# A change to a kernel

A Trainium2 kernel in raw Bass. Each change is traced through the code before it is run; then its result is given, and at the end why.

## The inputs

From the reference program:

~~~python
D_MODEL = 1024
BATCH = 1
SEQ = 512
DEPTH = 1
D_MIX = D_MODEL
D_HG = D_MIX // 2
HG_HEAD_DIM = 128
HG_HEADS = D_HG // HG_HEAD_DIM
D_RG = D_MIX - D_HG
RG_BLOCKS = 8
RG_BLOCK_DIM = D_RG // RG_BLOCKS
RG_CONV_W = 4
RG_CONV_LEFT = RG_CONV_W // 2
RG_C = 8.0
D_FF = 2816
CHUNK = 64
EPS = 1e-6
N_MOD = 9
IN_COLS = 5 * D_HG + 2 * D_RG
kernel_name = "hymba_hgrn2_rglru_macaron_adaln"
~~~

The reference program's inputs, by name, type and shape:

~~~text
x: float32 [1, 512, 1024]
c: float32 [1, 1024]
w_ada: float32 [1, 1024, 9216]
b_ada: float32 [1, 9216]
ffn1_norm: float32 [1, 1024]
ffn1_w1: float32 [1, 1024, 2816]
ffn1_w3: float32 [1, 1024, 2816]
ffn1_w2: float32 [1, 2816, 1024]
mix_norm: float32 [1, 1024]
w_in: float32 [1, 1024, 3584]
hg_lb_fwd: float32 [2, 512]
hg_lb_bwd: float32 [2, 512]
hg_out_norm: float32 [1, 128]
rg_conv_w: float32 [1, 4, 512]
rg_conv_b: float32 [1, 512]
rg_wa_fwd: float32 [1, 8, 64, 64]
rg_ba_fwd: float32 [1, 512]
rg_wx_fwd: float32 [1, 8, 64, 64]
rg_bx_fwd: float32 [1, 512]
rg_lam_fwd: float32 [1, 512]
rg_wa_bwd: float32 [1, 8, 64, 64]
rg_ba_bwd: float32 [1, 512]
rg_wx_bwd: float32 [1, 8, 64, 64]
rg_bx_bwd: float32 [1, 512]
rg_lam_bwd: float32 [1, 512]
w_out: float32 [1, 1024, 1024]
ffn2_norm: float32 [1, 1024]
ffn2_w1: float32 [1, 1024, 2816]
ffn2_w3: float32 [1, 1024, 2816]
ffn2_w2: float32 [1, 2816, 1024]
final_norm: float32 [1024]
~~~

## The kernel

This version passes the check below. Parts that the changes do not touch are left out, as marked.

~~~python
from contextlib import ExitStack
import numpy as np
import concourse.bass as bass
from concourse import mybir
F32 = mybir.dt.float32
F32R = mybir.dt.float32r
U8 = mybir.dt.uint8
ALU = mybir.AluOpType
ACT = mybir.ActivationFunctionType
P = 128
T = 512
D = 1024
FF = 2816
KD = D // P
KF = FF // P
TC = T // P
HEADS = 4
RT = 4
N_MOD = 9
# ... lines 20 to 25 stand in the diff
N_Z = 28
U_OUT = U_MIX + N_Z
U_FFN2 = U_OUT + 8
N_UNITS = U_FFN2 + 3 * KF
Z_UNITS = ([("v", 0), ("v", 1)] + [("rx", i) for i in range(4)] + [("v", 2), ("v", 3)]
           + [(w, 0) for w in "qfb"] + [("g", 0), ("g", 1)] + [(w, 1) for w in "qfb"] + [("g", 2), ("g", 3)]
           + [(w, 2) for w in "qfb"] + [("gate", 0), ("gate", 1)]
# ... lines 33 to 38 stand in the diff
VEC = {}
_at = 0
for _name, _n in (("c", 8), ("b_ada", 72), ("norm0", 8), ("norm1", 8), ("norm2", 8), ("norm3", 8),
# ... lines 42 to 45 left out
def build(nc, xt, wu, wada, vecs_in, bd_in, consts_in, out):
    with ExitStack() as ctx:
        place = [nc.sbuf_base + (-nc.sbuf_base) % 64]
        def at(name, shape, dt, offset):
            n = int(np.prod(shape[1:])) * (1 if dt == U8 else 4)
            return nc.alloc_sbuf_tensor_at(name, shape, dt, offset=offset), offset + (n + 63) // 64 * 64
        def sb(name, shape, dt=F32):
            t, place[0] = at(name, shape, dt, place[0])
            return t
        def sem(name):
            return ctx.enter_context(nc.semaphore(name))
# ... lines 57 to 65 left out
        ones = sb("ones", [P, P])
# ... lines 67 to 82 left out
        ghi, off = at("ghi", [P, KF, T], F32R, off)
        glo, off = at("glo", [P, KF, T], F32R, off)
        sq, off = at("sq", [P, 4, T], F32, off)
# ... lines 86 to 91 left out
        yhi, _ = at("yhi", [P, KD, T], F32R, h_at)
        ylo, _ = at("ylo", [P, KD, T], F32R, h_at + KD * T * 4)
# ... lines 94 to 121 left out
        psum = ctx.enter_context(nc.psum_tensor("psum", [P, 8, T], F32))
        bank = [psum[:, b, :] for b in range(8)]
        modp = psum[:, 5, 0:8]
        def sums(n):
            return bank[(6, 6, 0, 6, 7)[n]][:, 0:TC]
        def rb(n):
            return bank[(7, 7, 1, 7, 7)[n]]
        vecs_loaded, x_loaded, mix_loaded = sem("vecs_loaded"), sem("x_loaded"), sem("mix_loaded")
        ada_first = [sem(f"ada_first{i}") for i in range(4)]
        ada_loaded = [sem(f"ada_loaded{i}") for i in range(4)]
        raw_loaded = [sem(f"raw_loaded{i}") for i in range(2)]
        hi_done, lo_done, unit_used = sem("hi_done"), sem("lo_done"), sem("unit_used")
        ones_set, cs_done, small_done = sem("ones_set"), sem("cs_done"), sem("small_done")
        ada_added, mod_summed, mod_ready = sem("ada_added"), sem("mod_summed"), sem("mod_ready")
        cols_ready = sem("cols_ready")
# ... lines 137 to 143 stand in the diff
        v_copied, z_evac, rxp_zero = sem("v_copied"), sem("z_evac"), sem("rxp_zero")
        conv_step, xc_ready = sem("conv_step"), sem("xc_ready")
        gates_summed, gate_evac, tanh_done, a_done = sem("gates_summed"), sem("gate_evac"), sem("tanh_done"), sem("a_done")
        a2_done, one_a2, root_done = sem("a2_done"), sem("one_a2"), sem("root_done")
        rg_step, rg_scanned = sem("rg_step"), sem("rg_scanned")
        clamped, k_done, ln_done = sem("clamped"), sem("k_done"), sem("ln_done")
        cum_step, cum_ready, tot_ready, etot_done = sem("cum_step"), sem("cum_ready"), sem("tot_ready"), sem("etot_done")
        dif_done, dec_done, qk_done, far_done = sem("dif_done"), sem("dec_done"), sem("qk_done"), sem("far_done")
        scored, blk_copied, blk_masked = sem("scored"), sem("blk_copied"), sem("blk_masked")
        pv_done, osb_done, osq_done, osum_done = sem("pv_done"), sem("osb_done"), sem("osq_done"), sem("osum_done")
        orms_done, orinv_done, odiag_done, orb_done = sem("orms_done"), sem("orinv_done"), sem("odiag_done"), sem("orb_done")
        on_step, on_done, yrg_done, yhi_done, y_ready = (sem("on_step"), sem("on_done"), sem("yrg_done"),
                                                         sem("yhi_done"), sem("y_ready"))
        def vec(name, i=0, n=1):
            return vecs[:, VEC[name] + i:VEC[name] + i + n]
        def mod(name, i=0, n=1):
            m = MODS.index(name) * KD + i
            return mods[:, m:m + n]
# ... lines 162 to 168 stand in the diff
        def evac_wait(eng, h, s):
            if s < 4:
                eng.wait_ge(blk_copied, 4 * h + s + 1)
            else:
                eng.wait_ge(blk_masked, (STEPS - 4) * h + s - 3)
        def step_before(h, s, n):
            g = STEPS * h + s - n
            return (g // STEPS, g % STEPS) if g >= 0 else None
        block = ctx.enter_context(nc.Block())
        @block.sync
        def _(sp_):
# ... lines 180 to 192 left out
            with sp_.Fori(1, N_UNITS // 2) as j:
                for s in range(2):
                    sp_.wait_ge(lo_done, 2 * j + (s - 1))
                    sp_.dma_start(raw[:, s, :], wu[bass.ds(2 * j + s, 1)].rearrange("a p n -> p (a n)")
# ... lines 197 to 201 left out
        @block.gpsimd
        def _(pool):
            def add_squares(n, part):
# ... lines 205 to 214 stand in the diff
                for k in range(8):
                    pool.wait_ge(ada_added, 8 * j + (k - 3))
                    pool.dma_start(ada[:, k % 4, :], wada[bass.ds(8 * j + k, 1)].rearrange("a p n -> p (a n)")
                                   ).then_inc(ada_loaded[k % 4], 16)
# ... lines 219 to 225 stand in the diff
            def square_a(dr, ct):
                gi = RT * dr + ct
                pool.wait_ge(a_done, gi + 1)
# ... lines 229 to 234 left out
            for h in range(HEADS):
# ... lines 236 to 239 left out
                nc.gpsimd.tensor_tensor(dif[:, 1].rearrange("p l (c t) -> p l c t", c=TC),
                                        tot[:].unsqueeze(3).broadcast_to([P, 2, TC, P]),
                                        cum[:, p].rearrange("p l (c t) -> p l c t", c=TC),
# ... lines 243 to 262 left out
        def _(act):
            def hi(j, slot):
                act.wait_ge(raw_loaded[slot], 16 * (j + 1))
                if not (isinstance(j, int) and j == 0):
                    act.wait_ge(unit_used, 2 * j + (slot - 1))
                nc.scalar.activation(whi[:, slot, :], raw[:, slot, :], ACT.Copy).then_inc(hi_done, 1)
            def hi_u(u):
                if u < N_UNITS:
                    hi(u // 2, u % 2)
            def square(n, d):
                if n == 0:
                    act.wait_ge(x_loaded, 16 * 2)
# ... lines 275 to 286 stand in the diff
                    act.wait_ge(mod_ready, 2)
                for d in range(KD):
# ... lines 289 to 291 left out
            def up_step(n, f, fp, i):
                j = (U_FFN1, U_FFN2)[n] // 2 + 2 * i + fp
                hi(j + 1, 0)
                act.wait_ge(unit_used, 2 * j + 1)
                if not (isinstance(f, int) and KF * n + f == 0):
                    act.wait_ge(gate_prod, f + KF * n)
                nc.scalar.activation(silu_sb[:], bank[fp], ACT.Silu).then_inc(silu_done, 1)
                hi(j + 1, 1)
                act.wait_ge(gate_prod, f + (KF * n + 1))
                nc.scalar.activation(ghi[:, bass.ds(f, 1), :].rearrange("p a t -> p (a t)"), g32[:],
                                     ACT.Copy).then_inc(ghi_done, 1)
            def ffn_up(n):
# ... lines 304 to 306 left out
                with act.Fori(1, KF // 2) as i:
                    for fp in range(2):
                        up_step(n, 2 * i + fp, fp, i)
            def ffn_down(n):
                norm = (1, 3)[n]
                u0 = (U_FFN1, U_FFN2)[n] + 2 * KF
                nc.scalar.preload_act_table(ACT.Sqrt)
                for half in range(2):
                    u = u0 + HALF_UNITS * half
                    hi_u(u + 2)
# ... lines 317 to 328 stand in the diff
            act.wait_ge(vecs_loaded, 32)
            nc.scalar.activation(cs[:], vec("c", 0, 8), ACT.Silu).then_inc(cs_done, 1)
# ... lines 331 to 334 left out
            for d in range(KD):
                square(0, d)
# ... lines 337 to 345 left out
            def z_bank(m):
                act.wait_ge(unit_used, U_MIX + m + 1)
                return bank[m % 2]
            def z_post(m):
                what, i = Z_UNITS[m]
                hi_u(U_MIX + m + 2)
                if what == "v":
                    if i == 3:
                        act.wait_ge(unit_used, U_MIX + m + 1)
                        for c in range(TC):
                            nc.scalar.activation(vn[:, c, :], bank[2 + c], ACT.Copy, scale=0.5).then_inc(v_copied, 1)
                    return
                src = z_bank(m)
                if what == "rx":
                    nc.scalar.activation(rxp[:, i, 2:2 + T], src, ACT.Copy).then_inc(z_evac, 1)
                elif what == "g":
                    nc.scalar.activation(sg[:, i, :], src, ACT.Tanh, scale=0.5).then_inc(z_evac, 1)
                elif what == "gate":
                    act.wait_ge(rg_scanned, RT + i + 1)
                    nc.scalar.activation(gg[:, i, :], src, ACT.Copy).then_inc(z_evac, 1)
                else:
                    if what == "q" and i >= 2:
                        act.wait_ge(qk_done, 10 * (i - 1))
                        act.wait_ge(scored, STEPS * (i - 1))
                    slot = {"f": 0, "q": 1, "b": 2}[what]
                    nc.scalar.activation(w3[:, i % 2, slot, :], src, ACT.Tanh, scale=0.5).then_inc(z_evac, 1)
# ... lines 372 to 420 left out
            def block_copy(h, s):
                act.wait_ge(scored, STEPS * h + s + 1)
# ... lines 423 to 435 left out
            def o_copy(h):
# ... lines 437 to 442 left out
                nc.scalar.activation(osb, bank[6], ACT.Copy).then_inc(osb_done, 1)
                nc.scalar.activation(osq, bank[6], ACT.Square).then_inc(osq_done, 1)
# ... lines 445 to 448 left out
            def gelu(k):
                act.wait_ge(z_evac, EVACS[zi[("gate", k)]])
                nc.scalar.activation(gg[:, k, :], gg[:, k, :], ACT.Gelu_apprx_tanh).then_inc(gelu_done, 1)
            def y_upper(k):
# ... lines 453 to 456 left out
                act.wait_ge(unit_used, U_OUT)
                src = hr[:, k, :] if k < RT else on[:, k - RT, :]
                nc.scalar.activation(yhi[:, k, :], src, ACT.Copy).then_inc(yhi_done, 1)
# ... lines 460 to 477 left out
            for r in range(HEADS):
                first = zi[("q", r + 1)] if r < 3 else None
# ... lines 480 to 486 left out
                for g, steps in enumerate(STEPS_AT[r == 3]):
# ... lines 488 to 501 left out
                    if r < 3:
# ... lines 503 to 505 left out
                        if g % 2:
                            z_post(first + g // 2)
                        if g == 6:
                            logs(r + 1)
                    if r == 0 and 4 <= g < 8:
# ... lines 511 to 522 stand in the diff
                            y_upper(6)
# ... lines 524 to 536 stand in the diff
            h_upper(2)
            ffn_up(1)
            ffn_down(1)
        @block.vector
        def _(dve):
            def lo(j, slot):
                dve.wait_ge(hi_done, 2 * j + (slot + 1))
                nc.vector.tensor_tensor(wlo[:, slot, :], raw[:, slot, :], whi[:, slot, :],
                                        ALU.subtract).then_inc(lo_done, 1)
            def lo_u(u):
                if u < N_UNITS:
                    lo(u // 2, u % 2)
            def ada_add(j, k):
# ... lines 550 to 563 left out
                else:
                    nc.vector.scalar_tensor_tensor(dst[:], ada[:, k % 4, :], cs[:, k:k + 1], acc[:], ALU.mult,
                                                   ALU.add).then_inc(ada_added, 1)
            def mod_bias(j):
                dve.wait_ge(mod_summed, j + 1)
                nc.vector.tensor_tensor(mods[:, bass.ds(8 * j, 8)], modp, vecs[:, bass.ds(8 * j + VEC["b_ada"], 8)],
                                        ALU.add).then_inc(mod_ready, 1)
            def rms_inverse(n, done, r_done, d_done):
# ... lines 572 to 574 left out
                nc.vector.tensor_tensor(diag[:], ident[:].unsqueeze(1).broadcast_to([P, TC, P]),
                                        rinv[:].unsqueeze(2).broadcast_to([P, TC, P]), ALU.mult).then_inc(d_done, 1)
            def h_split(n):
                dve.wait_ge(rb_done, n + 1)
                dve.wait_ge(cols_ready, 2 * n + 1)
                for d in range(KD + 1):
# ... lines 581 to 589 left out
                    if d:
                        dve.wait_ge(hhi_done, KD * n + d)
                        nc.vector.scalar_tensor_tensor(hlo[:, d - 1, :], tmp[:, (d - 1) % 2, :], mod(SHIFT[n], d - 1),
                                                       hhi[:, d - 1, :], ALU.add, ALU.subtract).then_inc(hlo_done, 1)
            def up_step(n, f, fp, i, mod_j=None):
                j = (U_FFN1, U_FFN2)[n] // 2 + 2 * i + fp
# ... lines 596 to 599 left out
                dve.wait_ge(unit_used, 2 * j + 2)
                dve.wait_ge(silu_done, f + (KF * n + 1))
                if not (isinstance(f, int) and KF * n + f == 0):
                    dve.wait_ge(glo_done, f + KF * n)
                nc.vector.tensor_tensor(g32[:], silu_sb[:], bank[2 + fp], ALU.mult).then_inc(gate_prod, 1)
                lo(j + 1, 1)
                dve.wait_ge(ghi_done, f + (KF * n + 1))
                nc.vector.tensor_tensor(glo[:, bass.ds(f, 1), :].rearrange("p a t -> p (a t)"), g32[:],
                                        ghi[:, bass.ds(f, 1), :].rearrange("p a t -> p (a t)"),
                                        ALU.subtract).then_inc(glo_done, 1)
# ... lines 610 to 620 stand in the diff
                g, sc = ("g1", "g2", "g3")[n], ("sc2", "sc3")[n] if n < 2 else None
                dve.wait_ge(mod_ready, N_MOD)
                nc.vector.tensor_scalar(gates[:, KD * n:KD * n + KD], mod(g, 0, KD), (0.5, 1.0, 0.5)[n], None,
                                        ALU.mult).then_inc(cols_ready, 1)
                if sc:
                    nc.vector.scalar_tensor_tensor(scale[:, KD * (n + 1):KD * (n + 2)], mod(sc, 0, KD), 1.0,
                                                   vec(f"norm{n + 1}", 0, KD), ALU.add, ALU.mult).then_inc(cols_ready, 1)
            def ffn_down(n):
                branch, u0 = (0, 2)[n], (U_FFN1, U_FFN2)[n] + 2 * KF
                columns(branch)
                dve.wait_ge(cols_ready, (3, 6)[n])
                for half in range(2):
                    u = u0 + HALF_UNITS * half
                    lo_u(u + 2)
# ... lines 635 to 646 stand in the diff
            nc.vector.memset(ones[:], 1.0).then_inc(ones_set, 1)
            nc.vector.memset(epst[:], EPS).then_inc(ones_set, 1)
            dve.wait_ge(vecs_loaded, 32)
            chain = [0]
            def step(ins):
                chain[0] += 1
                ins.then_inc(cum_step, 1)
# ... lines 654 to 663 left out
            step(nc.vector.tensor_scalar(ym, y_, 2.0, None, ALU.add))
# ... lines 665 to 686 left out
            nc.vector.tensor_scalar(omk, lbm, -1.0, 1.0, ALU.mult, ALU.add).then_inc(small_done, 1)
# ... lines 688 to 719 left out
            def convolve(ct):
                dve.wait_ge(z_evac, ct + 1)
                dve.wait_ge(rxp_zero, 2)
                for j in range(4):
                    tap = vec("conv_w", 4 * j + ct)
                    src = rxp[:, ct, j:j + T]
                    if j == 0:
                        ins = nc.vector.tensor_scalar(xc[:, ct, :], src, tap, vec("conv_b", ct), ALU.mult, ALU.add)
                    else:
                        ins = nc.vector.scalar_tensor_tensor(xc[:, ct, :], src, tap, xc[:, ct, :], ALU.mult, ALU.add)
                    if j < 3:
                        conv[0] += 1
                        ins.then_inc(conv_step, 1)
                        dve.wait_ge(conv_step, conv[0])
                ins.then_inc(xc_ready, 1)
# ... lines 735 to 739 left out
            def recur(dr, ct):
                def rstep(ins):
                    rg[0] += 1
                    ins.then_inc(rg_step, 1)
# ... lines 744 to 754 left out
            def z_post(m):
                what, i = Z_UNITS[m]
                lo_u(U_MIX + m + 2)
                if what in "qg":
                    dst = w3[:, i % 2, 1, :] if what == "q" else sg[:, i, :]
                    dve.wait_ge(z_evac, EVACS[m])
                    nc.vector.scalar_tensor_tensor(dst, dst, 1.0, bank[m % 2], ALU.add, ALU.mult).then_inc(zq_done, 1)
                if what in "fb":
                    t = w3[:, i % 2, 2 * "fb".index(what), :]
                    dve.wait_ge(z_evac, EVACS[m])
                    nc.vector.tensor_scalar(t, t, TANH_MIN, None, ALU.max).then_inc(clamped, 1)
            def sum_logs(h):
# ... lines 767 to 776 left out
                nc.vector.tensor_tensor_scan(cum[:, p, 0, :], resets[:], lg[:, 0:T], 0.0, ALU.mult,
                                             ALU.add).then_inc(cum_ready, 1)
                nc.vector.tensor_tensor_scan(cum[:, p, 1, :], resets[:], late[:, 0:T], 0.0, ALU.mult,
                                             ALU.add).then_inc(cum_ready, 1)
                dve.wait_ge(cum_ready, 2 * h + 2)
                nc.vector.tensor_copy(tot[:, 0, :], cum[:, p, 0, P - 1:T:P]).then_inc(tot_ready, 1)
                nc.vector.tensor_tensor(tot[:, 1, :], cum[:, p, 1, P - 1:T:P], lgend[:], ALU.add).then_inc(tot_ready, 1)
            def decayed(h, e):
                p = h % 2
                if e in (0, 1) and h:
                    dve.wait_ge(scored, STEPS * (h - 1) + 10 + e)
                elif e in (2, 3):
                    dve.wait_ge(scored, STEPS * h + 3)
                elif e >= 4:
                    dve.wait_ge(scored, STEPS * h + e)
                if e < 9:
                    dve.wait_ge(dec_done, 9 * h + e + 1)
                if e < 2:
                    if e == 0:
                        dve.wait_ge(k_done, 2 * h + 2)
                        dve.wait_ge(zq_done, QG_COUNT[("q", h)])
# ... lines 798 to 806 left out
                else:
                    nc.vector.tensor_tensor(qk[:, 1, 1, :], w3[:, p, 0, :], w3[:, p, 2, :], ALU.add).then_inc(qk_done, 1)
            def decay_far(h):
                dve.wait_ge(qk_done, 10 * h + 2)
                dve.wait_ge(etot_done, h + 1)
                for i, (e, lane, c, by) in enumerate(((0, 0, 3, 2), (1, 0, 0, 1), (1, 1, 0, 1), (0, 1, 3, 2))):
                    ins = nc.vector.tensor_scalar(far[:, i, :], qk[:, e, lane, c * P:(c + 1) * P],
                                                  etot[:, h % 2, lane, by:by + 1], None, ALU.mult)
                ins.then_inc(far_done, 1)
# ... lines 816 to 819 left out
            def mask_in_block(h, s):
                dve.wait_ge(scored, STEPS * h + s + 1)
# ... lines 822 to 835 left out
            def y_rg(k):
                dve.wait_ge(gelu_done, k + 1)
# ... lines 838 to 840 left out
            def y_lower(k):
                dve.wait_ge(yhi_done, k + 1)
                src = hr[:, k, :] if k < RT else on[:, k - RT, :]
                nc.vector.tensor_tensor(ylo[:, k, :], src, yhi[:, k, :], ALU.subtract).then_inc(y_ready, 1)
# ... lines 845 to 861 left out
            z_post(10)
            sum_logs(0)
            recur(0, 2)
            z_post(11)
            far_scores(0)
            recur(0, 3)
            z_post(12)
            for r in range(HEADS):
                first = zi[("q", r + 1)] if r < 3 else None
# ... lines 871 to 876 left out
                for g, steps in enumerate(gaps):
                    for s in steps:
                        if s >= 2 and s < STEPS - 1:
# ... lines 880 to 893 stand in the diff
                    if r == 0 and 5 <= g < 9:
                        one_minus_a2(1, g - 5)
                    if r == 1 and g in (5, 8):
                        recur(1, g // 8)
# ... lines 898 to 910 stand in the diff
                    far_scores(r + 1)
                    z_post(first + 4)
                else:
# ... lines 914 to 928 stand in the diff
            h_split(2)
            for fp in range(2):
                up_step(1, fp, fp, 0)
            with dve.Fori(1, KF // 2) as i:
# ... lines 933 to 940 left out
        def _(pe):
            def three(dst, slot, col, rhi, rlo, start, stop):
                a, b = whi[:, slot, col:col + P], wlo[:, slot, col:col + P]
                nc.tensor.matmul(dst, a, rhi, start=start, stop=False)
                nc.tensor.matmul(dst, a, rlo, start=False, stop=False)
                return nc.tensor.matmul(dst, b, rhi, start=False, stop=stop)
            def up_step(n, f, fp, i):
                j = (U_FFN1, U_FFN2)[n] // 2 + 2 * i + fp
                if isinstance(f, int) and f == 0:
                    pe.wait_ge(lo_done, 2 * j + 2)
                    for k in range(KD):
                        pe.wait_ge(hlo_done, KD * (0, 2)[n] + k + 1)
                        for s in range(2):
                            ins = three(bank[2 * s], s, k * P, hhi[:, k, :], hlo[:, k, :], k == 0, k == KD - 1)
                            if k == KD - 1:
                                ins.then_inc(unit_used, 1)
                    return
                for s in range(2):
                    pe.wait_ge(lo_done, 2 * j + (s + 1))
                    if not (isinstance(f, int) and f < 2) or n:
                        pe.wait_ge((silu_done, gate_prod)[s], f + (KF * n - 1))
                    for k in range(KD):
                        ins = three(bank[2 * s + fp], s, k * P, hhi[:, k, :], hlo[:, k, :], k == 0, k == KD - 1)
                    ins.then_inc(unit_used, 1)
            def mod_sum(j):
                pe.wait_ge(ada_added, 8 * j + 8)
                if not (isinstance(j, int) and j == 0):
                    pe.wait_ge(mod_ready, 1 * j)
                for t in range(KD):
# ... lines 970 to 981 stand in the diff
                    rhi, rlo = rhs(t)
                    for d in range(4):
# ... lines 984 to 996 stand in the diff
                            pe.wait_ge(glo_done, KF * n + 2)
                            pe.wait_ge(mod_ready, N_MOD)
# ... lines 999 to 1005 stand in the diff
                                pe.wait_ge(lo_done, 2 * i + (v + 1))
# ... lines 1007 to 1046 stand in the diff
            def norm_rb(n):
                pe.wait_ge(diag_done, n + 1)
                nc.tensor.matmul(rb(n), ones[:], diag[:].rearrange("p c t -> p (c t)"), start=True,
                                 stop=True).then_inc(rb_done, 1)
# ... lines 1051 to 1056 stand in the diff
            keep_busy(4, 7)
            for fp in range(2):
                up_step(0, fp, fp, 0)
            with pe.Fori(1, 8) as i:
# ... lines 1061 to 1063 left out
            with pe.Fori(8, KF // 2) as i:
# ... lines 1065 to 1069 left out
            def z_half(m, part):
                u = U_MIX + m
                what, i = Z_UNITS[m]
                if part == 0:
                    pe.wait_ge(lo_done, u + 1)
                if what == "v":
# ... lines 1076 to 1081 left out
                    for c in range(TC):
# ... lines 1083 to 1085 left out
                        ins = nc.tensor.matmul(dst, hlo[:, k, cc], a, start=False, stop=(k == KD - 1))
                else:
                    if part == 0 and m >= 4:
                        pe.wait_ge(z_evac, EVACS[m - 2])
                        if Z_UNITS[m - 2] in QG_COUNT:
                            pe.wait_ge(zq_done, QG_COUNT[Z_UNITS[m - 2]])
                    for k in range(4 * part, 4 * part + 4):
                        if m == 2:
                            pe.wait_ge(hlo_done, KD + k + 1)
                        ins = three(bank[m % 2], u % 2, k * P, hhi[:, k, :], hlo[:, k, :], k == 0, k == KD - 1)
                if part == 1:
                    ins.then_inc(unit_used, 1)
# ... lines 1098 to 1100 left out
            def gate_sums(dr, ct):
# ... lines 1102 to 1108 left out
                for w in range(2):
                    ins = nc.tensor.matmul(bank[gate_bank(dr, ct) + w], bd[:, 2 * dr + w, ct, :], xc[:, ct, :], start=True, stop=True)
                ins.then_inc(gates_summed, 1)
            def scores(h, s):
                before = step_before(h, s, 2)
                if before is None:
                    pe.wait_ge(v_copied, TC)
                else:
                    evac_wait(pe, *before)
# ... lines 1118 to 1134 left out
                for i, (k, q) in enumerate(pairs):
                    ins = nc.tensor.matmul(dst[:, i * P:(i + 1) * P], k, q, start=True, stop=True)
                ins.then_inc(scored, 1)
            def pv(h):
# ... lines 1139 to 1145 left out
                for c in range(TC):
                    ins = nc.tensor.matmul(bank[6], vn[:, c, h * P:(h + 1) * P],
                                           pt[:, 4 * c:4 * c + 4, :].rearrange("p b t -> p (b t)"), start=(c == 0),
                                           stop=(c == TC - 1))
                ins.then_inc(pv_done, 1)
            def o_sums(h):
# ... lines 1152 to 1154 left out
                for c in range(TC):
                    ins = nc.tensor.matmul(sums(4)[:, c:c + 1], osq[:, c * P:(c + 1) * P], ones[:, 0:1], start=True,
                                           stop=True)
                ins.then_inc(osum_done, 1)
            def o_rb(h):
# ... lines 1160 to 1183 stand in the diff
                    gate_sums(0, m - 4)
            for r in range(HEADS):
                first = zi[("q", r + 1)] if r < 3 else None
# ... lines 1187 to 1194 stand in the diff
                        scores(r, s)
                    if r and g == (1 if r == 3 else 3):
                        o_sums(r - 1)
                    if r and g == (3 if r == 3 else 6):
# ... lines 1199 to 1215 stand in the diff
            with pe.Fori(1, KF // 2) as i:
                for fp in range(2):
                    up_step(1, 2 * i + fp, fp, i)
# ... lines 1219 to 1227 stand in the diff
def _cols(v):
    return np.ascontiguousarray(v).reshape(-1, P).T
# ... lines 1230 to 1245 stand in the diff
    vecs = [_cols(i["c"][0]), _cols(i["b_ada"][0].reshape(N_MOD, D)[order].reshape(-1)),
            _cols(i["ffn1_norm"][0]), _cols(i["mix_norm"][0]), _cols(i["ffn2_norm"][0]), _cols(i["final_norm"]),
            _cols(i["hg_lb_fwd"][0]), _cols(i["hg_lb_bwd"][0]), _cols(i["hg_lb_fwd"][1]), _cols(i["hg_lb_bwd"][1]),
            _cols(i["hg_out_norm"][0]), _cols(i["rg_conv_w"][0].reshape(-1)), _cols(i["rg_conv_b"][0])]
    for a, b in (("rg_ba_fwd", "rg_ba_bwd"), ("rg_bx_fwd", "rg_bx_bwd"), ("rg_lam_fwd", "rg_lam_bwd")):
        vecs += [_cols(i[a][0]), _cols(i[b][0])]
    bd = np.zeros((P, 4, RT, P), np.float32)
# ... lines 1253 to 1256 left out
    xor = np.arange(P)[:, None] ^ np.arange(P)[None, :]
    mask = np.stack([xor < w for w in (64, 32, 16, 8, 4, 2, 1)], axis=1).astype(np.float32)
    resets = np.ones((P, T), np.float32)
    resets[:, ::P] = 0.0
    return {
        "xt": np.ascontiguousarray(i["x"][0].T), "wu": np.ascontiguousarray(np.concatenate(units)),
        "wada": np.ascontiguousarray(wada), "vecs": np.ascontiguousarray(np.concatenate(vecs, axis=1)),
        "bd": bd, "consts": np.concatenate([np.eye(P, dtype=np.float32), resets, mask.reshape(P, 7 * P)], axis=1),
# ... lines 1265 to 1275 left out
~~~

## The check

Each version is built for the chip and then run in the instruction-level simulator with its race detector on. The run must end, and the outputs must be finite and agree with the reference within bounds. A version can fail by a data race, a semaphore race, a deadlock, NaN or inf, wrong values, a read of memory that it has not written, or a refusal by the build. The simulator fills memory that was never written with NaN and refuses most reads of bytes that still belong to an earlier tile.

## Change 1, to the kernel above

~~~diff
--- before.py
+++ after.py
@@ -20,6 +20,7 @@
 EPS = 1e-6
 UNIT = KD * P
 HALF_UNITS = KF // 2
+PAIR_UNITS = HALF_UNITS - 4
 LEVELS = (64, 32, 16, 8, 4, 2, 1)
 U_FFN1 = 0
 U_MIX = U_FFN1 + 3 * KF
@@ -33,6 +34,9 @@
            + [(w, 3) for w in "qfb"] + [("gate", 2), ("gate", 3)])
 EVACS = [sum(w != "v" for w, _ in Z_UNITS[:m + 1]) for m in range(len(Z_UNITS))]
 TANH_MIN = -1.0 + 2.0 ** -24
+OUT_BLOCKS = ([(k, o) for k in range(6) for o in range(4)] + [(6, o) for o in range(4)]
+              + [(k, o) for k in range(7) for o in (4, 5)] + [(7, o) for o in range(6)]
+              + [(k, o) for o in (6, 7) for k in range(KD)])
 Z_COLUMN = {"q": 0, "f": 512, "b": 1024, "v": 1536, "g": 2048, "rx": 2560, "gate": 3072}
 MODS = ("sc1", "sh1", "g1", "sh2", "sc2", "g2", "sh3", "sc3", "g3")
 MOD_AT = {"sh1": 0, "sc1": 1, "g1": 2, "sh2": 3, "sc2": 4, "g2": 5, "sh3": 6, "sc3": 7, "g3": 8}
@@ -137,7 +141,7 @@
         sq_done, sq_added, sq_used, rms_done, rinv_done = sem("sq_done"), sem("sq_added"), sem("sq_used"), sem("rms_done"), sem("rinv_done")
         diag_done, rb_done, htmp_done = sem("diag_done"), sem("rb_done"), sem("htmp_done")
         hhi_done, hlo_done = sem("hhi_done"), sem("hlo_done")
-        tile_done, zq_done, gelu_done = sem("tile_done"), sem("zq_done"), sem("gelu_done")
+        zq_done, gelu_done = sem("zq_done"), sem("gelu_done")
         silu_done, gate_prod, ghi_done, glo_done = sem("silu_done"), sem("gate_prod"), sem("ghi_done"), sem("glo_done")
         x_ready, out_ready, stored = sem("x_ready"), sem("out_ready"), sem("stored")
         masks_set = sem("masks_set")
@@ -162,7 +166,7 @@
         SHIFT = ("sh1", "sh2", "sh3")
         STEPS = 4 + len(LEVELS)
         STEPS_AT = ([[0], [1, 2]] + [[g + 1] for g in range(2, 10)],
-                    [[0], [1, 2], [3, 4], [5, 6], [7, 8], [9, 10]])
+                    [[0, 1], [2, 3], [4], [5, 6], [7], [8, 9], [10]])
         QG_COUNT = {z: 1 + sum(w in "qg" for w, _ in Z_UNITS[:m]) for m, z in enumerate(Z_UNITS) if z[0] in "qg"}
         def gate_bank(dr, ct):
             return 6 - 4 * (dr and ct % 2)
@@ -205,10 +209,14 @@
                 if part == 0:
                     pool.wait_ge(sq_done, KD * n + 4)
                     nc.gpsimd.tensor_tensor(sq[:, 0:2, :], sq[:, 0:2, :], sq[:, 2:4, :], ALU.add).then_inc(sq_added, 1)
-                    pool.wait_ge(sq_added, 3 * n + 1)
+                    pool.wait_ge(sq_added, 4 * n + 1)
+                    nc.gpsimd.tensor_tensor(sq[:, 0, :], sq[:, 0, :], sq[:, 1, :], ALU.add).then_inc(sq_added, 1)
                 else:
                     pool.wait_ge(sq_done, KD * n + 6)
-                nc.gpsimd.tensor_tensor(sq[:, 0, :], sq[:, 0, :], sq[:, 1, :], ALU.add).then_inc(sq_added, 1)
+                    nc.gpsimd.tensor_tensor(sq[:, 0, :], sq[:, 0, :], sq[:, 1, :], ALU.add).then_inc(sq_added, 1)
+                    pool.wait_ge(sq_done, KD * n + 7)
+                    pool.wait_ge(sq_added, 4 * n + 3)
+                    nc.gpsimd.tensor_tensor(sq[:, 0, :], sq[:, 0, :], sq[:, 2, :], ALU.add).then_inc(sq_added, 1)
             add_squares(0, 0)
             add_squares(0, 1)
             with pool.Fori(2, N_MOD) as j:
@@ -219,7 +227,7 @@
             add_squares(1, 0)
             add_squares(1, 1)
             pool.wait_ge(unit_used, U_MIX)
-            pool.wait_ge(sq_used, 4 * 2)
+            pool.wait_ge(sq_used, 3 * 2)
             pool.dma_start(bd[:], bd_in).then_inc(mix_loaded, 16)
             pool.dma_start(mask_f, consts_in[:, P + T:P + T + 7 * P]).then_inc(mix_loaded, 16)
             pool.dma_start(resets[:], consts_in[:, P:P + T]).then_inc(mix_loaded, 16)
@@ -275,12 +283,12 @@
                 else:
                     act.wait_ge(x_ready, KD * (n - 1) + d + 1)
                 if d >= 4:
-                    act.wait_ge(sq_used, 4 * n + 1)
+                    act.wait_ge(sq_used, 3 * n + 1)
                 elif n:
-                    act.wait_ge(sq_used, 4 * n)
+                    act.wait_ge(sq_used, 3 * n)
                 nc.scalar.activation(sq[:, d % 4, :], x[:, d, :], ACT.Square).then_inc(sq_done, 1)
             def root(n):
-                act.wait_ge(sq_used, 4 * (n + 1))
+                act.wait_ge(sq_used, 3 * (n + 1))
                 nc.scalar.activation(rms[:], sums(n), ACT.Sqrt, bias=epst[:], scale=1.0 / D).then_inc(rms_done, 1)
             def h_upper(n):
                 if n == 0:
@@ -317,12 +325,13 @@
                     if half:
                         for d in range(4):
                             square(norm, d)
-                    with act.Fori(0, (HALF_UNITS - 1) // 2 - half) as i:
+                    with act.Fori(0, (PAIR_UNITS if half else HALF_UNITS - 1) // 2) as i:
                         for s in range(2):
                             v = u + 3 + s
                             hi(i + v // 2, v % 2)
-                hi_u(u + HALF_UNITS)
                 for d in range(4, KD):
+                    if d < 7:
+                        hi_u(u + PAIR_UNITS + d - 2)
                     square(norm, d)
                 root(norm)
                 hi_u(u + HALF_UNITS + 1)
@@ -511,12 +520,12 @@
                         gate_post(1, g - 4)
                         rg_exp(1, g - 4)
                     if r == 3:
-                        if g % 2:
-                            hi_u(U_OUT + g // 2 + 2)
-                        if g == 0:
+                        if g and g % 2 == 0:
+                            hi_u(U_OUT + g // 2 + 1)
+                        if g == 1:
                             y_upper(2)
                             y_upper(3)
-                        if g == 2:
+                        if g == 3:
                             y_upper(4)
                             y_upper(5)
                         if g == 5:
@@ -524,13 +533,13 @@
             nc.scalar.preload_act_table(ACT.Sqrt)
             o_copy(3)
             o_root(3)
+            hi_u(U_OUT + 5)
             y_upper(7)
-            for m in range(3, 7):
-                hi_u(U_OUT + m + 2)
-                if m == 4:
-                    for d in range(4):
-                        square(2, d)
-            for d in range(4, KD):
+            for m in range(6, 8):
+                hi_u(U_OUT + m)
+            for d in range(KD):
+                if d == 6:
+                    hi_u(U_FFN2)
                 square(2, d)
             root(2)
             hi_u(U_OUT + 9)
@@ -610,11 +619,11 @@
                 for k in ks[2:4]:
                     ada_add(mod_j, k)
             def update(n, d, src):
-                if d in (4, 5, 6):
-                    dve.wait_ge(tile_done, 3 * n + d - 3)
-                else:
-                    dve.wait_ge(unit_used, (U_FFN1 + 2 * KF, U_OUT, U_FFN2 + 2 * KF)[n]
-                                + (HALF_UNITS, 4, HALF_UNITS)[n] * (1 + d // 4))
+                if n == 1:
+                    dve.wait_ge(unit_used, U_OUT + max(6, d + 1))
+                else:
+                    dve.wait_ge(unit_used, (U_FFN1, U_FFN2)[n // 2] + 2 * KF + HALF_UNITS
+                                + (0 if d < 4 else PAIR_UNITS + d - 3))
                 nc.vector.scalar_tensor_tensor(x[:, d, :], src, gates[:, KD * n + d:KD * n + d + 1], x[:, d, :],
                                                ALU.mult, ALU.add).then_inc(x_ready, 1)
             def columns(n):
@@ -635,12 +644,13 @@
                     if half:
                         for d in range(4):
                             update(branch, d, bank[4 + d])
-                    with dve.Fori(0, (HALF_UNITS - 1) // 2 - half) as i:
+                    with dve.Fori(0, (PAIR_UNITS if half else HALF_UNITS - 1) // 2) as i:
                         for s in range(2):
                             v = u + 3 + s
                             lo(i + v // 2, v % 2)
-                lo_u(u + HALF_UNITS)
                 for d in range(4, KD):
+                    if d < 7:
+                        lo_u(u + PAIR_UNITS + d - 2)
                     update(branch, d, bank[d - 4])
                 rms_inverse((1, 3)[n], rms_done, rinv_done, diag_done)
                 lo_u(u + HALF_UNITS + 1)
@@ -880,14 +890,13 @@
                             decayed(r, s)
                         if s >= 5:
                             mask_in_block(r, s - 1)
-                    if g and g % 2 == 0:
-                        if r < 3:
-                            z_post(first + g // 2 - 1)
-                        else:
-                            lo_u(U_OUT + g // 2 + 1)
+                    if r < 3 and g and g % 2 == 0:
+                        z_post(first + g // 2 - 1)
+                    if r == 3 and g in (3, 5):
+                        lo_u(U_OUT + g // 2 + 1)
                     if r < 3 and g == 7:
                         sum_logs(r + 1)
-                    if r and g == (2 if r == 3 else 5):
+                    if r and g == (3 if r == 3 else 5):
                         rms_inverse(r - 1, orms_done, orinv_done, odiag_done)
                     if r and g == (4 if r == 3 else 7):
                         o_norm(r - 1)
@@ -898,13 +907,13 @@
                     if r == 2 and g in (2, 4):
                         recur(1, 1 + g // 2)
                         y_rg(g // 2 - 1)
-                    if r == 3 and g == 1:
+                    if r == 3 and g == 2:
                         y_lower(2)
                         y_lower(3)
-                    if r == 3 and g == 3:
+                    if r == 3 and g == 4:
                         y_lower(4)
                         y_lower(5)
-                    if r == 3 and g == 5:
+                    if r == 3 and g == 6:
                         y_lower(6)
                 mask_in_block(r, STEPS - 1)
                 if r < 3:
@@ -914,15 +923,15 @@
                     lo_u(U_OUT + 4)
             rms_inverse(3, orms_done, orinv_done, odiag_done)
             o_norm(3)
+            lo_u(U_OUT + 5)
             y_lower(7)
             columns(1)
             dve.wait_ge(cols_ready, 5)
-            for m in range(3, 7):
-                lo_u(U_OUT + m + 2)
-                if m == 4:
-                    for d in range(4):
-                        update(1, d, bank[d])
-            for d in range(4, KD):
+            for m in range(6, 8):
+                lo_u(U_OUT + m)
+            for d in range(KD):
+                if d == 6:
+                    lo_u(U_FFN2)
                 update(1, d, bank[d])
             rms_inverse(2, rms_done, rinv_done, diag_done)
             lo_u(U_OUT + 9)
@@ -970,12 +979,6 @@
                     ins = nc.tensor.matmul(modp[:, t:t + 1], fin[:, t * P:(t + 1) * P], ones[:, 0:1], start=True,
                                            stop=True)
                 ins.then_inc(mod_summed, 1)
-            def last_unit(slot, b0, rhs):
-                for d in range(4):
-                    for t in range(2):
-                        rhi, rlo = rhs(t)
-                        ins = three(bank[b0 + d], slot, (4 * t + d) * P, rhi, rlo, False, t == 1)
-                    ins.then_inc(unit_used if d == 3 else tile_done, 1)
             def down_unit(half, slot, rhs, first, last, wait_for):
                 wait_for()
                 for t in range(2):
@@ -984,13 +987,12 @@
                         ins = three(bank[(4, 0)[half] + d], slot, (4 * t + d) * P, rhi, rlo, first and t == 0,
                                     last and t == 1)
                 ins.then_inc(unit_used, 1)
+            def rhs_of(k):
+                return lambda t: tuple(g[:, bass.ds(k + t, 1), :].rearrange("p a t -> p (a t)") for g in (ghi, glo))
             def ffn_down(n):
                 u0 = (U_FFN1, U_FFN2)[n] + 2 * KF
                 for half in range(2):
                     u = u0 + HALF_UNITS * half
-                    def rhs_of(k):
-                        return lambda t: tuple(g[:, bass.ds(k + t, 1), :].rearrange("p a t -> p (a t)")
-                                               for g in (ghi, glo))
                     def wait_for(u=u, half=half):
                         pe.wait_ge(lo_done, u + 1)
                         if half == 0:
@@ -999,7 +1001,7 @@
                         else:
                             pe.wait_ge(glo_done, KF * n + KF)
                     down_unit(half, u % 2, rhs_of(0), True, False, wait_for)
-                    with pe.Fori(0, (HALF_UNITS - 1) // 2 - 1) as i:
+                    with pe.Fori(0, (PAIR_UNITS - 1 if half else HALF_UNITS - 3) // 2) as i:
                         for s in range(2):
                             v = u + 1 + s
                             def wait_in(v=v, s=s, half=half):
@@ -1007,40 +1009,43 @@
                                 if half == 0:
                                     pe.wait_ge(glo_done, 4 * i + (KF * n + 4 + 2 * s))
                             down_unit(half, v % 2, rhs_of(4 * i + (2 + 2 * s)), False, False, wait_in)
-                    if half:
-                        norm_sums((1, 3)[n], 0)
-                    for s in range(2):
-                        v = u + HALF_UNITS - 2 + s
-                        def wait_last(v=v, s=s, half=half):
-                            pe.wait_ge(lo_done, v + 1)
-                            if half == 0:
+                    if half == 0:
+                        for s in range(2):
+                            v = u + HALF_UNITS - 2 + s
+                            def wait_last(v=v, s=s):
+                                pe.wait_ge(lo_done, v + 1)
                                 pe.wait_ge(glo_done, KF * n + KF - 2 + 2 * s)
-                        if half and s:
-                            wait_last()
-                            last_unit(v % 2, 0, rhs_of(KF - 2))
-                        else:
-                            down_unit(half, v % 2, rhs_of(KF - 4 + 2 * s), False, s == 1, wait_last)
+                            down_unit(0, v % 2, rhs_of(KF - 4 + 2 * s), False, s == 1, wait_last)
+                norm_sums((1, 3)[n], 0)
+                for d in range(4):
+                    v = u0 + HALF_UNITS + PAIR_UNITS + d
+                    pe.wait_ge(lo_done, v + 1)
+                    for k in range(8):
+                        rhi, rlo = rhs_of(KF - 8 + k)(0)
+                        ins = three(bank[d], v % 2, k * P, rhi, rlo, False, k == 7)
+                    ins.then_inc(unit_used, 1)
             def norm_sums(n, part):
                 if part == 0:
                     if n == 0:
                         pe.wait_ge(ones_set, 2)
                     else:
                         pe.wait_ge(x_ready, KD * (n - 1) + 4)
-                for i, slot in (((0, 0),), ((1, 0), (2, 2), (3, 3)))[part]:
-                    if i < 2:
-                        pe.wait_ge(sq_added, 3 * n + 2 + i)
-                    else:
-                        pe.wait_ge(sq_done, KD * n + 5 + i)
-                    for c in range(TC):
-                        ins = nc.tensor.matmul(sums(n)[:, c:c + 1], sq[:, slot, c * P:(c + 1) * P], ones[:, 0:1],
-                                               start=(i == 0 and c == 0), stop=(i == 3), skip_group_check=True)
-                    ins.then_inc(sq_used, 1)
+                if part < 2:
+                    pe.wait_ge(sq_added, 4 * n + 2 + 2 * part)
+                else:
+                    pe.wait_ge(sq_done, KD * n + 8)
+                slot = (0, 0, 3)[part]
+                for c in range(TC):
+                    ins = nc.tensor.matmul(sums(n)[:, c:c + 1], sq[:, slot, c * P:(c + 1) * P], ones[:, 0:1],
+                                           start=(part == 0 and c == 0), stop=(part == 2), skip_group_check=True)
+                ins.then_inc(sq_used, 1)
             def keep_busy(b, n):
                 for _ in range(n):
                     nc.tensor.matmul(bank[b][:, 0:P], ident[:], ones[:], start=True, stop=True)
             def norm_turn(n, b):
+                norm_sums(n, 1)
                 keep_busy(b, 2)
-                norm_sums(n, 1)
+                norm_sums(n, 2)
                 keep_busy(b, 3)
                 norm_rb(n)
                 keep_busy(b, 11)
@@ -1051,6 +1056,7 @@
             norm_sums(0, 0)
             mod_sum(0)
             norm_sums(0, 1)
+            norm_sums(0, 2)
             keep_busy(4, 4)
             norm_rb(0)
             mod_sum(1)
@@ -1160,24 +1166,24 @@
                 pe.wait_ge(odiag_done, h + 1)
                 nc.tensor.matmul(rb(4), ones[:], diag[:].rearrange("p c t -> p (c t)"), start=True,
                                  stop=True).then_inc(orb_done, 1)
-            def out_half(m, part):
-                half, kk = m // 4, m % 4
-                u = U_OUT + m
-                if part == 0:
-                    pe.wait_ge(lo_done, u + 1)
-                    if m == 0:
-                        pe.wait_ge(z_evac, N_Z - 4)
+            def out_blocks(first, behind):
+                for n in range(first, behind):
+                    k, o = OUT_BLOCKS[n]
+                    u = U_OUT + n // 8
+                    if n % 8 == 0:
+                        pe.wait_ge(lo_done, u + 1)
+                    if n == 0:
+                        pe.wait_ge(z_evac, EVACS[-1])
                         pe.wait_ge(gate_evac, 16)
-                    if m == 4:
+                    if n == OUT_BLOCKS.index((0, 4)):
+                        evac_wait(pe, 3, STEPS - 1)
+                    if n == OUT_BLOCKS.index((0, 6)):
                         pe.wait_ge(on_done, HEADS)
-                k = 2 * kk + part
-                if half == 0:
-                    pe.wait_ge(y_ready, k + 1)
-                for d in range(4):
-                    ins = three(bank[4 * half + d], u % 2, (4 * part + d) * P, yhi[:, k, :], ylo[:, k, :], k == 0,
-                                k == KD - 1)
-                if part == 1:
-                    ins.then_inc(unit_used, 1)
+                    if o == 0:
+                        pe.wait_ge(y_ready, k + 1)
+                    ins = three(bank[o], u % 2, n % 8 * P, yhi[:, k, :], ylo[:, k, :], k == 0, k == KD - 1)
+                    if n % 8 == 7:
+                        ins.then_inc(unit_used, 1)
             for m in range(13):
                 z_unit(m)
                 if 4 <= m < 8:
@@ -1187,8 +1193,8 @@
                 for g, steps in enumerate(STEPS_AT[r == 3]):
                     if r < 3:
                         z_half(first + g // 2, g % 2)
-                    else:
-                        out_half(g // 2, g % 2)
+                    elif g:
+                        out_blocks(4 * (g - 1), 4 * g)
                     if r and g == 0:
                         pv(r - 1)
                     for s in steps:
@@ -1199,17 +1205,15 @@
                         o_rb(r - 1)
                     if r == 0 and 3 <= g < 7:
                         gate_sums(1, g - 3)
+            out_blocks(24, 28)
             pv(3)
+            out_blocks(28, 30)
             o_sums(3)
-            out_half(3, 0)
+            out_blocks(30, 32)
             o_rb(3)
-            out_half(3, 1)
-            for m in range(4, 7):
-                out_half(m, 0)
-                out_half(m, 1)
+            out_blocks(32, 60)
             norm_sums(2, 0)
-            pe.wait_ge(lo_done, U_OUT + 8)
-            last_unit((U_OUT + 7) % 2, 4, lambda t: (yhi[:, 6 + t, :], ylo[:, 6 + t, :]))
+            out_blocks(60, 64)
             norm_turn(2, 2)
             for fp in range(2):
                 up_step(1, fp, fp, 0)
@@ -1219,9 +1223,10 @@
             ffn_down(1)
             norm_sums(3, 1)
             norm_rb(3)
-def _down_units(w):
-    n = w.shape[0] // 256
-    return w.reshape(n, 2, P, 2, 4, P).transpose(3, 0, 2, 1, 4, 5).reshape(2 * n, P, UNIT)
+def _block_units(w, blocks):
+    b = w.reshape(-1, P, KD, P).transpose(0, 2, 1, 3)
+    k, o = (np.array(v) for v in zip(*blocks))
+    return b[k, o].reshape(-1, 8, P, P).transpose(0, 2, 1, 3).reshape(-1, P, UNIT)
 def _col_units(w):
     n = w.shape[1] // P
     return w.reshape(KD, P, n, P).transpose(2, 1, 0, 3).reshape(n, P, UNIT)
@@ -1230,16 +1235,18 @@
 def layout(inputs):
     i = {k: np.asarray(v) for k, v in inputs.items()}
     units = []
+    down = ([(k, o) for k in range(KF) for o in range(4)] + [(k, o) for k in range(2 * PAIR_UNITS) for o in range(4, KD)]
+            + [(k, o) for o in range(4, KD) for k in range(2 * PAIR_UNITS, KF)])
     def ffn(w1, w3, w2):
         units.append(np.stack([_col_units(w1), _col_units(w3)], axis=1).reshape(2 * KF, P, UNIT))
-        units.append(_down_units(w2))
+        units.append(_block_units(w2, down))
     ffn(i["ffn1_w1"][0], i["ffn1_w3"][0], i["ffn1_w2"][0])
     w_in = i["w_in"][0]
     v = w_in[:, Z_COLUMN["v"]:Z_COLUMN["v"] + T].reshape(4, 2, P, T).transpose(0, 2, 1, 3).reshape(4, P, UNIT)
     z = _col_units(w_in)
     units.append(np.stack([v[t] if what == "v" else z[Z_COLUMN[what] // P + t] for what, t in Z_UNITS]))
     w_out = i["w_out"][0]
-    units.append(_down_units(np.concatenate([w_out[T:], w_out[:T]])))
+    units.append(_block_units(np.concatenate([w_out[T:], w_out[:T]]), OUT_BLOCKS))
     ffn(i["ffn2_w1"][0], i["ffn2_w3"][0], i["ffn2_w2"][0])
     order = [MOD_AT[m] for m in MODS]
     wada = i["w_ada"][0].reshape(KD, P, N_MOD, D).transpose(2, 0, 1, 3)[order].reshape(N_MOD * KD, P, D)
~~~

### Trace

1. Hunks in order.
   - Constants: `PAIR_UNITS` = 11 - 4 = 7; `OUT_BLOCKS` lists 64 (k, o) pairs.
   - `tile_done` is removed; the last head's `STEPS_AT` has 7 groups.
   - Pool `add_squares`: `sq` slots, `sq_added` now four per norm; the mixer load waits `sq_used` 6.
   - ScalarE `square`, `root`: `sq_used` thresholds counted by 3. ScalarE `ffn_down`, head 3 and the out projection: order of `hi_u`, `y_upper` and `square`.
   - VectorE `update`: new `unit_used` thresholds; matching `lo_u` and `y_lower` moves.
   - TensorE: `last_unit` is removed; half 1 ends with four per-column units; `norm_sums` has parts 0, 1, 2; `norm_turn` calls 1 and 2; `norm_sums(0, 2)` is added; `out_half` becomes `out_blocks`; the tail's context lines stand.
   - Host: `_block_units` replaces `_down_units`.

2. Weight layout. `b[k, o]` picks a 128x128 block, and eight of them are laid side by side. For half 0, unit m holds k=2m with o 0..3, then k=2m+1, so block column 4t+d matches `(4 * t + d) * P`. Half 1's first 7 units cover k 0..13 with o 4..7. The last four hold one o each with k 14..21, read at `k * P` with `rhs_of(KF - 8 + k)`. The values agree.

3. TensorE trips in half 1. One unit precedes the loop, and `(PAIR_UNITS - 1) // 2` = 3 trips give units 1..6 with rhs k from 2 up to 4*2+2+2 = 12, then 13. Units 7..10 are the columns. Half 0: 1 + 2*4 + 2 = 11. Both halves have 11 units, so `unit_used` keeps its numbering.

4. Split order. In half 1, with u' its first unit, ScalarE and VectorE make u'+2, then u'+3..u'+8 in three trips, then u'+9, u'+10, u'+11 at d = 4, 5, 6, then u'+12 after the norm. `hi(u'+9)` waits `unit_used` u'+8, met when column d=4 (unit u'+7) ends; column d=6 then waits `lo_done` u'+10. Could the squares hold up this chain? `square(norm, 4)` needs `sq_used` 3n+1, which part 0 gives before the columns. No cycle arises here.

5. Updates. For d < 4 the threshold is u0+11, half 0 complete. For d=4 it is u0+11+8, the first column; for d=7 it is u0+22. Each threshold matches the column's final matmul.

6. `sq_added` and the slots. Part 0 gives 4n+1 and 4n+2; part 1 adds slots 0 and 1 (4n+3), waits `sq_done` 8n+7, then adds slot 2 (4n+4). TensorE part 1 waits 4n+4 and part 2 waits `sq_done` 8n+8 for slot 3. Does square d=4 overwrite slot 0 too soon? `act.wait_ge(sq_used, 3 * n + 1)` follows TensorE's read of it.

7. PSUM for the sums. Only part 0, c == 0, has start, so bits are cleared once and the later parts accumulate, as the Trainium skill's PSUM page describes for `first_mm`. For n=2 the sums are in bank 0, and `pe.wait_ge(x_ready, KD * (n - 1) + 4)` = 12 orders them after VectorE reads banks 0..3. `keep_busy(2, ..)` comes after that.

8. Head 3. Groups g = 1..6 issue blocks 0..23, k 0..5 into banks 0..3. Unit 2 (n=16, g=5) needs `lo_done` U_OUT+3, made by VectorE at g=3 from `hi_u(U_OUT+2)` at ScalarE g=2, which waits unit 0 (n=7, TensorE g=2). Block k=2 at g=3 needs `y_ready` 3, made at VectorE g=2. For k=6, `y_lower(6)` at g=6 follows `o_norm(2)` at g=4, whose `o_rb(2)` is at TensorE g=3. The chain runs forward. The score bank choice is in left-out lines; banks 4 and 5 begin only after `evac_wait(pe, 3, STEPS - 1)`, and banks 6 and 7 after `on_done` HEADS.

9. Rest of the out projection. Blocks 42..47 finish o 0..5 in unit 5, hence `max(6, d + 1)`; o=6 ends unit 6 and o=7 unit 7. Squares d >= 4 wait `sq_used` 7, given after block 59, whose split `lo_u(U_OUT + 7)` precedes the updates. This closes.

10. Who calls each part of `norm_sums`? Each call now makes one `sq_used` increment: `ins.then_inc(sq_used, 1)` stands outside the loop over c.
    - n=0: parts 0, 1 and 2 are called: 3.
    - n=2: part 0, then `norm_turn(2, 2)` with parts 1 and 2: total at most 9. The n=1 turn is in left-out lines, but `ffn_down(0)` calls part 0, and a `norm_turn` would give the other two.
    - n=3: `ffn_down(1)` calls `norm_sums(3, 0)`. The tail is then `norm_sums(3, 1)` followed directly by `norm_rb(3)`.

    The old part 1 covered three slots and made three increments; the new one covers only slot 0. No `norm_sums(3, 2)` follows, and the TensorE block ends there.

11. Following that: `sq_used` ends at 9 + 2 = 11. `ffn_down(1)` on ScalarE calls `root(3)`, with `act.wait_ge(sq_used, 3 * (n + 1))` = 12. TensorE sits in `norm_rb(3)` at `pe.wait_ge(diag_done, n + 1)` = 4. The diagonal comes from VectorE's `rms_inverse(3, rms_done, ...)`, which needs `rms_done` from that `root(3)`. ScalarE waits for ever, VectorE waits on ScalarE, and TensorE on VectorE. Even without the cycle nothing later on TensorE raises `sq_used`.

12. Weighing. The earlier phases close on the printed waits, and no race or wrong operand was found ahead of the final norm. The missing third part is certain on every schedule, so the forecast is a run that stops at the last RMS norm with `sq_used` at 11 of 12.

Verdict before the run: it deadlocks (chance of passing: 3 in 100).

### Result

The version deadlocked.

~~~text
DeadlockException: Deadlock detected!
simulate(): machine quiescent with 20 timeline(s) still parked — deadlock:
  core 0 I-1395: parked on SemWait { wait: SyncWait { sync_type: semaphore, id: 125, ant_name: Some("sq_used"), wait_mode: sem_ge_imm, wait_value: Some(12), wait_reg: None }, receive_overhead_ns: 8 }
  core 0 I-166: parked on SemWait { wait: SyncWait { sync_type: semaphore, id: 140, ant_name: Some("out_ready"), wait_mode: sem_ge_imm, wait_value: Some(1), wait_reg: None }, receive_overhead_ns: 0 }
  core 0 I-2741: parked on SemWait { wait: SyncWait { sync_type: semaphore, id: 126, ant_name: Some("rms_done"), wait_mode: sem_ge_imm, wait_value: Some(4), wait_reg: None }, receive_overhead_ns: 7 }
[cut]
~~~

## Trying a fix

Steps 10 and 11 found this fault. The message's `sq_used` wait for 12 is `root(3)`, and its `rms_done` wait for 4 is `rms_inverse(3, ...)`. The count stops at 11, so the TensorE tail has to supply the missing part 2 before `norm_rb(3)`.

~~~diff
--- before.py
+++ after.py
@@ -1223,4 +1223,5 @@
             ffn_down(1)
             norm_sums(3, 1)
+            norm_sums(3, 2)
             norm_rb(3)
 def _block_units(w, blocks):
~~~

The added call waits for `sq_done` 32, which the eighth square of norm 3 gives without needing `root(3)`. It sums slot 3 into the same PSUM columns with start false and raises `sq_used` to 12, so `root(3)`, the inverse and the diagonal follow. It writes before `root(3)` reads. The remaining risk is a wrong value, also in the reordered out projection, or a race in the final stores, since a deadlocked run compared no outputs and did not reach the stores. Chance of passing: 88 in 100.

The patched version passed the check.

The run confirms the patch: with part 2 called in the tail the program ends and its outputs agree, so the patch cures the fault and gives up no part of the change. The value and race risks that the forecast named did not show; the patched version was not run on a chip. The reading of the `rms_done` wait as `rms_inverse(3, ...)` rests partly on left-out lines.

## Why change 1 failed

Each `norm_sums` call now sums one slot and makes one increment, so every norm needs three calls before `root` may read. Before the change, part 1 covered slots 0, 2 and 3 with three increments, so the tail's single call of part 1 completed the four that `root` then waited for. The rule comes from the code and the message.

A lowered threshold would end the wait but leave slot 3, the square of the last column block, out of the sum.

On a chip (not run) the wait would also never be met: the Trainium skill's page on hangs lists unsatisfiable semaphore waits as a cause.

The trace in hindsight. The trace's forecast was right, and by the real cause. Step 10 decided it by asking who calls each part, and step 11 turned that into a total to hold against the wait. Both hold.

Recounted: half 1 is 1 + 6 + 4 = 11 units; blocks 42..47 finish columns 0 to 5; `lo_done` for the third out unit is U_OUT+3.

Step 10's turn for n=1 rested on left-out lines; the patched version settles it, as it differs from the failing one by one call and passes. Step 8 left the score banks open for the same reason; that the patched version runs with the race detector settles it in the simulator only. The trace named no second fault, and none showed.

To carry over. When a helper's work is split into more parts and its increments are recounted, list every call site, the tail outside the shared wrapper included, and add up the increments against each wait for every index.
